# A change to a kernel

A Trainium2 kernel in Tile for eight cores. Each change is traced through the code before it is run; then its result is given, and at the end why.

## The inputs

From the reference program:

~~~python
D_MODEL = 1024
BATCH = 1
SEQ = 1024
DEPTH = 1
CONV_CH = D_MODEL // 2
CONV_K = 3
N_HEADS = 8
HEAD_DIM = (D_MODEL // 2) // N_HEADS
N_KV_HEADS = 2
GQA = N_HEADS // N_KV_HEADS
N_BRANCH = 3
CMP_BLOCK = 32
CMP_STRIDE = 16
CMP_HIDDEN = 256
SEL_BLOCK = 64
SEL_TOP = 16
WINDOW = 512
Q_BLOCK = 128
D_FF = ((8 * D_MODEL // 3 + 255) // 256) * 256
NORM_EPS = 1e-6
kernel_name = "hymba_conv_nsa_alibi_block"
_drawn_inputs = setup_float32
def setup_float32(seed: int = 0) -> dict:
    key = jax.random.key(0)
    ks = jax.random.split(key, 20)
    nrm = jax.random.normal
    d_in = sum(_proj_sizes())
    f = jnp.float32
    return {
        "x": nrm(ks[0], (BATCH, SEQ, D_MODEL), f),
        "norm1_g": 1.0 + 0.1 * nrm(ks[1], (DEPTH, D_MODEL), f),
        "w_in": nrm(ks[2], (DEPTH, D_MODEL, d_in), f) * D_MODEL ** -0.5,
        "conv_w": nrm(ks[3], (DEPTH, CONV_K, CONV_CH), f) * CONV_K ** -0.5,
        "k_cmp_pos": 0.1 * nrm(ks[4], (DEPTH, CMP_BLOCK, HEAD_DIM), f),
        "k_cmp_w1": nrm(ks[5], (DEPTH, CMP_BLOCK * HEAD_DIM, CMP_HIDDEN), f) * (CMP_BLOCK * HEAD_DIM) ** -0.5,
        "k_cmp_w2": nrm(ks[6], (DEPTH, CMP_HIDDEN, HEAD_DIM), f) * CMP_HIDDEN ** -0.5,
        "v_cmp_pos": 0.1 * nrm(ks[7], (DEPTH, CMP_BLOCK, HEAD_DIM), f),
        "v_cmp_w1": nrm(ks[8], (DEPTH, CMP_BLOCK * HEAD_DIM, CMP_HIDDEN), f) * (CMP_BLOCK * HEAD_DIM) ** -0.5,
        "v_cmp_w2": nrm(ks[9], (DEPTH, CMP_HIDDEN, HEAD_DIM), f) * CMP_HIDDEN ** -0.5,
        "gn_conv_g": 1.0 + 0.1 * nrm(ks[10], (DEPTH, CONV_CH), f),
        "gn_nsa_g": 1.0 + 0.1 * nrm(ks[11], (DEPTH, N_HEADS * HEAD_DIM), f),
        "w_out": nrm(ks[12], (DEPTH, CONV_CH + N_HEADS * HEAD_DIM, D_MODEL), f) * (CONV_CH + N_HEADS * HEAD_DIM) ** -0.5,
        "norm2_g": 1.0 + 0.1 * nrm(ks[13], (DEPTH, D_MODEL), f),
        "w_gate": nrm(ks[14], (DEPTH, D_MODEL, D_FF), f) * D_MODEL ** -0.5,
        "w_up": nrm(ks[15], (DEPTH, D_MODEL, D_FF), f) * D_MODEL ** -0.5,
        "w_down": nrm(ks[16], (DEPTH, D_FF, D_MODEL), f) * D_FF ** -0.5,
        "norm_f_g": 1.0 + 0.1 * nrm(ks[17], (D_MODEL,), f),
    }
def setup_float32(seed=0):
    import zlib
    import numpy as np
    out = dict(_drawn_inputs(seed))
    spreads = {}
    factors = {'k_cmp_pos': 8.0}
    for name, (base, spread) in spreads.items():
        noise = np.random.default_rng([zlib.crc32(name.encode()), seed]).standard_normal(out[name].shape)
        drawn = base * np.exp(spread * noise) if base else spread * noise
        out[name] = __import__('jax').numpy.asarray(drawn.astype(out[name].dtype))
    for name, factor in factors.items():
        out[name] = (out[name] * factor).astype(out[name].dtype)
    return out
def setup_inputs():
    return {k: jnp.asarray(v).astype(jnp.bfloat16) for k, v in setup_float32(0).items()}
~~~

## The kernel

This version passes the check below.

~~~python
import numpy as np
import ml_dtypes
import concourse.bass as bass
from concourse import mybir
from concourse.libnrt import PhysicalAddress
from concourse.masks import make_identity
from concourse.replica_groups import get_dma_mask_from_physical, logical_to_physical_core_id
AF = mybir.ActivationFunctionType
ALU = mybir.AluOpType
AX = mybir.AxisListType
BF = mybir.dt.bfloat16
F32 = mybir.dt.float32
GROUPS = [list(range(8))]
NEG = -1e30
GC = 0.7978845608028654
EPS = 1e-6
def input_shard_spec():
    return {
        "k_cmp_w1": (None, None, ("core_a", "core_b", "hbm")),
        "v_cmp_w1": (None, None, ("core_a", "core_b", "hbm")),
        "w_gate": (None, None, "hbm"),
        "w_up": (None, None, "hbm"),
        "w_down": (None, "hbm", None),
    }
def _to(arm, r):
    base = arm.logical - arm.logical % 8
    phys = logical_to_physical_core_id(base + r, arm.node_id_4)
    mask = get_dma_mask_from_physical(arm.pa.phys, phys)
    return dict(pid=PhysicalAddress.from_phys(phys).pnc, routing_id=arm.pa.rid, dma_engine_mask=mask)
def _landed(arm, senders):
    base = arm.logical - arm.logical % 8
    to = logical_to_physical_core_id(base + arm.logical % 8, arm.node_id_4)
    return sum(bin(get_dma_mask_from_physical(logical_to_physical_core_id(base + r, arm.node_id_4), to)).count("1")
               for r in senders)
def _tables():
    j = np.arange(1024)
    kc = np.stack([np.ones(1024), 32.0 * (j // 32), j % 32, np.ones(1024), np.ones(1024)])
    qc = np.zeros((8, 4, 1024))
    for h in range(8):
        s = 2.0 ** -(h + 1)
        qc[h] = np.stack([np.full(1024, s), np.full(1024, s), -s * 32.0 * (j // 32), -s * (j % 32)])
    ce = 16 * np.arange(63) + 31
    kcc = np.stack([np.ones(63), 32.0 * (ce // 32), ce % 32, np.ones(63), np.ones(63)])
    a = np.arange(128)
    mu = np.where(a[None, :] > a[:, None], NEG, 0.0)
    mw = np.where(a[None, :] <= a[:, None], NEG, 0.0)
    t = np.arange(1024)
    mc = np.where(ce[None, :] > t[:, None], NEG, 0.0)
    mcq = mc.reshape(8, 128, 63).transpose(1, 0, 2).reshape(128, 504)
    masks = np.concatenate([mu, mu.T, mw, mw.T, mcq], axis=1)
    hm = np.ones((8, 2))
    hm[0] = 0.0
    c = lambda v: np.ascontiguousarray(v).astype(ml_dtypes.bfloat16)
    return c(kc), c(qc), c(kcc), c(masks), c(mc.T), np.ascontiguousarray(hm).astype(np.float32)
def kernel(tc, ins, outs):
    nc = tc.nc
    out = outs[0]
    kc_np, qc_np, kcc_np, masks_np, mct_np, hm_np = _tables()
    t_kc = nc.inline_tensor(kc_np, name="t_kc")
    t_qc = nc.inline_tensor(qc_np, name="t_qc")
    t_kcc = nc.inline_tensor(kcc_np, name="t_kcc")
    t_masks = nc.inline_tensor(masks_np, name="t_masks")
    t_mct = nc.inline_tensor(mct_np, name="t_mct")
    t_hm = nc.inline_tensor(hm_np, name="t_hm")
    w_in = ins["w_in"][0].rearrange("(k p) c -> p k c", p=128)
    w_out = ins["w_out"][0].rearrange("(k p) c -> p k c", p=128)
    w_gate = ins["w_gate"][0].rearrange("(k p) c -> p k c", p=128)
    w_up = ins["w_up"][0].rearrange("(k p) c -> p k c", p=128)
    w_down = ins["w_down"][0].rearrange("(k p) c -> p k c", p=128)
    with tc.sbuf_pool(name="sb", bufs=1) as sb, tc.sbuf_pool(name="wk", bufs=2) as wk, \
            tc.psum_pool(name="pp", bufs=2) as pp:
        def ps_a(name, dt=F32, shape=None):
            return pp.tile(shape or [128, 512], dt, name=name, tag="pa", bufs=3)
        def ps_b(name, dt=F32, shape=None):
            return pp.tile(shape or [128, 512], dt, name=name, tag="pb", bufs=2)
        def ps_o(name, dt=F32, shape=None):
            return pp.tile(shape or [128, 512], dt, name=name, tag="po", bufs=1)
        def sml(name, dt=F32, shape=None):
            return pp.tile(shape or [128, 512], dt, name=name, tag="sml", bufs=1)
        def mid(name, dt=F32, shape=None):
            return pp.tile(shape or [128, 512], dt, name=name, tag="mid", bufs=1)
        def wslot(name, tag, shape=None):
            return sb.tile(shape or [128, 8, 512], BF, name=name, tag=tag)
        pid = nc.sync.partition_id()
        DC, DR = mybir.DependencyClass, mybir.DependencyReason
        def hold(ins_, on, cls=DC.Sync):
            tc.add_manual_dep(ins_.ins, on.ins.name, mybir.DependencyInfo(cls, DR.DATA), reason="load order")
        def ld(dst, src, on=None):
            d = nc.sync.dma_start(out=dst, in_=src)
            if on is not None:
                hold(d, on)
            return d
        E = mybir.EngineType
        order = tc.manual_schedule(engines={E.PE, E.Activation, E.DVE, E.SP})
        order.__enter__()
        warm = sb.tile([128, 512], BF, name="warm")
        nc.vector.memset(warm[:], 0.0)
        half_c = sb.tile([128, 1], F32, name="half_c")
        nc.vector.memset(half_c[:], -0.5)
        ones = sb.tile([128, 1], BF, name="ones")
        nc.vector.memset(ones[:], 1.0)
        x_sb = sb.tile([128, 1024], BF, name="x_sb", tag="t8")
        ld(x_sb[:], ins["x"][0, bass.ds(pid * 128, 128), :])
        wkv = sb.tile([128, 8, 792], BF, name="wkv", tag="B")
        wq = wslot("wq", "A")
        for half in range(2):
            ld(wkv[:, half * 4:half * 4 + 4], w_in[:, half * 4:half * 4 + 4, 2048:2840])
        vec2 = sb.tile([44, 128], BF, name="vec2")
        ld(vec2[0:12, :], ins["conv_w"].rearrange("o k (r f) -> (o k r) f", f=128))
        ld(vec2[12:28, :], ins["k_cmp_pos"].rearrange("o (r a) d -> (o r) (a d)", a=2))
        ld(vec2[28:44, :], ins["v_cmp_pos"].rearrange("o (r a) d -> (o r) (a d)", a=2))
        for half in range(2):
            ld(wq[:, half * 4:half * 4 + 4], w_in[:, half * 4:half * 4 + 4, 1536:2048])
        qas = {b: sb.tile([69, 1024], BF, name="qa" + b) for b in "swc"}
        kas = {b: sb.tile([69, 1024], BF, name="ka" + b) for b in "sw"}
        kac = sb.tile([69, 63], BF, name="kac")
        for b in "swc":
            ld(qas[b][65:69, :], t_qc[bass.ds(pid, 1)].rearrange("o r t -> (o r) t"))
        for b in "sw":
            ld(kas[b][64:69, :], t_kc[:, :])
        ld(kac[64:69, :], t_kcc[:, :])
        xh = sb.tile([2, 1024], BF, name="xh", tag="t2")
        hoff = nc.sync.snap((pid * 128 + 1022) % 1024)
        ld(xh[:], ins["x"][0, bass.ds(hoff, 2), :])
        hm = sb.tile([2, 1], F32, name="hm")
        ld(hm[:], t_hm[bass.ds(pid, 1), :].rearrange("o t -> t o"))
        vecs = sb.tile([24, 128], BF, name="vecs")
        nc.scalar.dma_start(out=vecs[0:8, :], in_=ins["norm1_g"].rearrange("o (r f) -> (o r) f", f=128))
        nc.scalar.dma_start(out=vecs[8:16, :], in_=ins["norm2_g"].rearrange("o (r f) -> (o r) f", f=128))
        nc.scalar.dma_start(out=vecs[16:20, :], in_=ins["gn_conv_g"].rearrange("o (r f) -> (o r) f", f=128))
        nc.scalar.dma_start(out=vecs[20:24, :], in_=ins["gn_nsa_g"].rearrange("o (r f) -> (o r) f", f=128))
        wact = sb.tile([128, 1], F32, name="wact")
        nc.scalar.activation(wact[:], warm[:, 0:1], AF.Exp)
        idt = sb.tile([128, 128], BF, name="idt")
        make_identity(nc, idt[:])
        vx = sb.tile([128, 8, 134], BF, name="vx", tag="t7")
        nc.gpsimd.memset(vx[:], 1.0)
        for b in "swc":
            nc.gpsimd.memset(qas[b][64:65, :], 0.0)
        vac = sb.tile([63, 65], BF, name="vac")
        nc.gpsimd.memset(vac[:, 64:65], 1.0)
        w1 = {kind: sb.tile([128, 16, 32], BF, name="w1" + kind) for kind in ("k", "v")}
        w2 = {kind: sb.tile([32, 8, 64], BF, name="w2" + kind) for kind in ("k", "v")}
        masks = sb.tile([128, 1016], BF, name="masks")
        mU, mUT, mW, mWT = (masks[:, i * 128:(i + 1) * 128] for i in range(4))
        mC = masks[:, 512:1016]
        mCT = sb.tile([63, 1024], BF, name="mCT")
        def rstd(ss, n, width, name):
            ms = sb.tile([n, 1], F32, name=name + "_ms")
            nc.gpsimd.tensor_scalar(ms[:], ss, 1.0 / width, EPS, op0=ALU.mult, op1=ALU.add)
            r = sb.tile([n, 1], F32, name=name + "_r")
            nc.gpsimd.tensor_tensor(r[:], ms[:], half_c[0:n], op=ALU.pow)
            return r
        wps = mid("wps")
        for _ in range(30):
            nc.tensor.matmul(wps[:, 0:256], warm[:, 0:128], warm[:, 0:256], start=True, stop=True)
        junk = sb.tile([128, 1024], BF, name="junk")
        ss1 = sb.tile([128, 1], F32, name="ss1")
        nc.scalar.activation(junk[:], x_sb[:], AF.Square, accum_out=ss1[:])
        r1 = rstd(ss1[:], 128, 1024, "n1")
        u = sb.tile([128, 1024], BF, name="u", tag="t3")
        nc.vector.tensor_scalar(u[:], x_sb[:], r1[:], None, op0=ALU.mult)
        pv = sml("pv", BF, [128, 24])
        nc.tensor.transpose(pv[:], vecs[:], idt[0:24, 0:24])
        vT = sb.tile([128, 24], F32, name="vT")
        nc.vector.tensor_copy(vT[:], pv[:])
        g1T, g2T, gcT, gnT = vT[:, 0:8], vT[:, 8:16], vT[:, 16:20], vT[:, 20:24]
        uT = sb.tile([128, 8, 130], BF, name="uT")
        ptrs = [ps_a("ptr", BF, [128, 4, 128]) for _ in range(2)]
        for k in range(8):
            nc.tensor.transpose(ptrs[k // 4][:, k % 4], u[:, k * 128:(k + 1) * 128], idt[:])
        nc.vector.tensor_tensor(uT[:, 0:4, 2:130], ptrs[0][:], g1T[:, 0:4].unsqueeze(2).to_broadcast([128, 4, 128]), op=ALU.mult)
        for k in range(4, 8):
            nc.scalar.activation(uT[:, k, 2:130], ptrs[1][:, k - 4], AF.Copy, scale=g1T[:, k:k + 1])
        xoff = [256, 512, 0, 128]
        cx = sb.tile([128, 4, 64], BF, name="cx")
        qx = sb.tile([64, 8, 128], BF, name="qx", tag="t6")
        kx = sb.tile([64, 8, 2, 128], BF, name="kx", tag="t4")
        rhs = lambda k: uT[:, k, 2:130]
        for a in (2, 3, 0, 1):
            pk = ps_a("pk", F32, [128, 128])
            for k in range(8):
                nc.tensor.matmul(pk[:], wkv[:, k, xoff[a]:xoff[a] + 128], rhs(k), start=k == 0, stop=k == 7)
            cp = nc.vector.tensor_copy if a in (2, 1) else nc.scalar.copy
            for h in range(2):
                hs = slice(h * 64, h * 64 + 64)
                if a < 2:
                    cp(kx[:, 4 * h:4 * h + 4, a], pk[hs].unsqueeze(1).to_broadcast([64, 4, 128]))
                else:
                    ev = pk[hs].rearrange("p (t e) -> p e t", e=2)
                    cp(cx[0:64, (a - 2) * 2 + h], ev[:, 0])
                    cxe = cp(cx[64:128, (a - 2) * 2 + h], ev[:, 1])
        for kind in ("k", "v"):
            ld(w1[kind][:], ins[kind + "_cmp_w1"][0].rearrange("(j p) c -> p j c", p=128), on=cxe)
        ck = sb.tile([128, 4, 8, 64], BF, name="ck", tag="t5")
        ckr = sb.tile([128, 8, 256], BF, name="ckr", tag="t9")
        with tc.collective(replica_groups=GROUPS, shared_outs=[ckr[:]], sems=1, stream="c") as cc:
            (s0,) = cc.sems
            cc.remote_dma_broadcast_einops(ckr[:], cx[:].rearrange("p a t -> p (a t)"), remote_sem=s0, repeat="R p f -> S p R f")
            cc.wait_inc(s0, 16, acquire=[ckr[:]])
        pvn = ps_b("pvn", F32, [128, 512])
        for k in range(8):
            nc.tensor.matmul(pvn[:, 0:128], rhs(k), wkv[:, k, 384:512], start=k == 0, stop=k == 7)
        for k in range(8):
            nc.tensor.matmul(pvn[:, 128:280], rhs(k), wkv[:, k, 640:792], start=k == 0, stop=k == 7)
        sg = sb.tile([128, 24], F32, name="sg")
        nc.scalar.activation(sg[:], pvn[:, 256:280], AF.Tanh, scale=0.5)
        for h in range(2):
            for b in range(2):
                nc.scalar.copy(vx[:, 4 * h:4 * h + 4, b * 65:b * 65 + 64],
                               pvn[:, b * 128 + h * 64:b * 128 + h * 64 + 64].unsqueeze(1).to_broadcast([128, 4, 64]))
        nc.vector.tensor_scalar(vx[:, :, 130:133], sg[:].rearrange("p (s b) -> p s b", b=3), 0.5, 0.5, op0=ALU.mult, op1=ALU.add)
        pqs = [ps_b("pq0", F32, [128, 2, 128]), mid("pq1", F32, [128, 2, 128])]
        for s in range(4):
            for k in range(8):
                nc.tensor.matmul(pqs[s // 2][:, s % 2], wq[:, k, s * 128:s * 128 + 128], rhs(k), start=k == 0, stop=k == 7)
        for e in range(2):
            nc.vector.tensor_scalar(qx[:, e:4:2], pqs[0][e * 64:e * 64 + 64], 0.125, None, op0=ALU.mult)
        for e in range(2):
            qxe = nc.scalar.activation(qx[:, 4 + e:8:2], pqs[1][e * 64:e * 64 + 64], AF.Copy, scale=0.125)
        ld(masks[:], t_masks[:, :], on=qxe)
        ld(mCT[:], t_mct[:, :])
        for kind in ("k", "v"):
            ld(w2[kind][:], ins[kind + "_cmp_w2"][0].rearrange("(r p) c -> p r c", p=32))
        vr = sb.tile([128, 8, 134], BF, name="vr")
        rt = lambda ap: ap.rearrange("p (r t) -> p r t", t=128)
        with tc.collective(replica_groups=GROUPS, shared_outs=[vr[:], qas["s"][:], kas["s"][:], kas["w"][:]], sems=4, stream="a") as cc:
            s0, s1, s2, s3 = cc.sems
            P2P = "R p S f -> S p R f"
            cc.remote_dma_broadcast_einops(rt(kas["s"][0:64, :]), kx[:, :, 0], remote_sem=s0, rearrange=P2P)
            cc.remote_dma_broadcast_einops(rt(kas["w"][0:64, :]), kx[:, :, 1], remote_sem=s1, rearrange=P2P)
            cc.remote_dma_broadcast_einops(vr[:], vx[:], remote_sem=s2, rearrange=P2P)
            cc.remote_dma_broadcast_einops(rt(qas["s"][0:64, :]), qx[:], remote_sem=s3, rearrange=P2P)
            cc.wait_inc(s0, 16, acquire=[kas["s"][:]])
            cc.wait_inc(s1, 16, acquire=[kas["w"][:]])
            cc.wait_inc(s2, 16, acquire=[vr[:]])
            xw = cc.wait_inc(s3, 16, acquire=[qas["s"][:]])
        pv2 = sml("pv2", BF, [128, 44])
        nc.tensor.transpose(pv2[:], vec2[:], idt[0:44, 0:44])
        cwT = sb.tile([128, 12], F32, name="cwT")
        nc.vector.tensor_copy(cwT[:], pv2[:, 0:12])
        posT = sb.tile([128, 32], BF, name="posT")
        nc.vector.tensor_copy(posT[:], pv2[:, 12:44])
        for a in range(4):
            nc.vector.tensor_copy(ck[:, a], ckr[:, :, a * 64:a * 64 + 64])
        ckf = ck[:].rearrange("p a r t -> p a (r t)")
        cb = sb.tile([32, 2], F32, name="cb")
        pb = ps_a("pb", F32, [32, 2])
        for ki, kind in enumerate(("k", "v")):
            for j in range(16):
                nc.tensor.matmul(pb[:, ki:ki + 1], w1[kind][:, j], posT[:, ki * 16 + j:ki * 16 + j + 1], start=j == 0, stop=j == 15)
        nc.vector.tensor_copy(cb[:], pb[:])
        ph = ps_a("ph", F32, [32, 4, 63])
        for ki, kind in enumerate(("k", "v")):
            for j in range(16):
                nc.tensor.matmul(ph[:, ki * 2:ki * 2 + 2], w1[kind][:, j], ckf[:, ki * 2:ki * 2 + 2, j:j + 497:8], start=j == 0, stop=j == 15)
        gt = [sb.tile([32, 4, 63], F32, name=f"gt{q}") for q in range(3)]
        hv, h2, h3 = gt
        for ki in range(2):
            nc.scalar.activation(hv[:, ki * 2:ki * 2 + 2], ph[:, ki * 2:ki * 2 + 2], AF.Identity, bias=cb[:, ki:ki + 1])
        nc.vector.tensor_tensor(h2[:], hv[:], hv[:], op=ALU.mult)
        nc.vector.tensor_scalar(h3[:], h2[:], 0.044715, 1.0, op0=ALU.mult, op1=ALU.add)
        nc.vector.tensor_tensor(h2[:], h3[:], hv[:], op=ALU.mult)
        nc.scalar.activation(h3[:], h2[:], AF.Tanh, scale=GC)
        hsb = sb.tile([32, 2, 2, 63], BF, name="hsb")
        nc.vector.scalar_tensor_tensor(hsb[:].rearrange("p k h n -> p (k h) n"), h3[:], 1.0, hv[:], op0=ALU.add, op1=ALU.mult)
        hx = sb.tile([32, 8, 2, 63], BF, name="hx")
        for h in range(2):
            nc.vector.tensor_copy(hx[:, 4 * h:4 * h + 4], hsb[:, :, h].unsqueeze(1).to_broadcast([32, 4, 2, 63]))
        hr = sb.tile([32, 8, 126], BF, name="hr")
        with tc.collective(replica_groups=GROUPS, shared_outs=[hr[:]], sems=1, stream="c") as cc:
            (s0,) = cc.sems
            cc.remote_dma_broadcast_einops(hr[:], hx[:].rearrange("p s k n -> p s (k n)"), remote_sem=s0, rearrange="R p S f -> S p R f")
            cc.wait_inc(s0, 16, acquire=[hr[:]])
        nc.gpsimd.tensor_copy(qas["w"][0:64, :], qas["s"][0:64, :])
        nc.gpsimd.tensor_copy(qas["c"][0:64, :], qas["s"][0:64, :])
        def halo():
            ssh = sb.tile([2, 1], F32, name="ssh")
            nc.scalar.activation(junk[0:2], xh[:], AF.Square, accum_out=ssh[:])
            rh = rstd(ssh[:], 2, 1024, "nh")
            rhm = sb.tile([2, 1], F32, name="rhm")
            nc.vector.tensor_tensor(rhm[:], rh[:], hm[:], op=ALU.mult)
            uh = sb.tile([2, 1024], BF, name="uh", tag="t1")
            nc.vector.tensor_scalar(uh[:], xh[:], rhm[:], None, op0=ALU.mult)
            pth = sml("pth", BF, [128, 8, 2])
            for k in range(8):
                nc.tensor.transpose(pth[:, k], uh[:, k * 128:(k + 1) * 128], idt[0:2, 0:2])
            nc.vector.tensor_tensor(uT[:, :, 0:2], pth[:], g1T.unsqueeze(2).to_broadcast([128, 8, 2]), op=ALU.mult)
        def cmp_kv():
            pkc = sml("pkc", F32, [64, 63])
            for r in range(8):
                nc.tensor.matmul(pkc[:], w2["k"][:, r], hr[:, r, 0:63], start=r == 0, stop=r == 7)
            last = nc.vector.tensor_scalar(kac[0:64, :], pkc[:], 0.5, None, op0=ALU.mult)
            pvc = mid("pvc", F32, [63, 64])
            for r in range(8):
                nc.tensor.matmul(pvc[:], hr[:, r, 63:126], w2["v"][:, r], start=r == 0, stop=r == 7)
            nc.vector.tensor_scalar(vac[:, 0:64], pvc[:], 0.5, None, op0=ALU.mult)
            return last
        o_x = sb.tile([128, 2, 8, 64], BF, name="o_x", tag="t6")
        o_acc = sb.tile([128, 8, 64], F32, name="o_acc", tag="t2")
        gcol = {"s": 131, "w": 132, "c": 130}
        vcol = {"s": 0, "w": 65}
        def add_group(i0, b, po, mode):
            isl = slice(i0, i0 + 4)
            pos = wk.tile([128, 4, 65], F32, name="pos", bufs=2)
            nc.scalar.copy(pos[:], po[:])
            rec = wk.tile([128, 4], F32, name="rec", bufs=4)
            if b == "c":
                nc.vector.tensor_scalar(rec[:], pos[:, :, 64], 1e-30, None, op0=ALU.max)
                nc.vector.reciprocal(rec[:], rec[:])
            else:
                nc.vector.reciprocal(rec[:], pos[:, :, 64])
            cf = wk.tile([128, 4], F32, name="cf", bufs=4)
            nc.vector.tensor_tensor(cf[:], rec[:], vr[:, isl, gcol[b]], op=ALU.mult)
            cfb = cf[:].unsqueeze(2).to_broadcast([128, 4, 64])
            if mode == "first":
                nc.gpsimd.tensor_tensor(o_acc[:, isl], pos[:, :, 0:64], cfb, op=ALU.mult)
            elif mode == "mid":
                tmp = wk.tile([128, 4, 64], F32, name="tmp", bufs=2)
                nc.gpsimd.tensor_tensor(tmp[:], pos[:, :, 0:64], cfb, op=ALU.mult)
                nc.gpsimd.tensor_tensor(o_acc[:, isl], tmp[:], o_acc[:, isl], op=ALU.add)
            else:
                tmp = wk.tile([128, 4, 64], F32, name="tmp", bufs=2)
                nc.vector.tensor_tensor(tmp[:], pos[:, :, 0:64], cfb, op=ALU.mult)
                for t in range(2):
                    two = lambda ap: ap.unsqueeze(2).to_broadcast([128, 2, 2, 64])
                    nc.vector.tensor_tensor(o_x[:, t, i0:i0 + 4].rearrange("p (a e) f -> p a e f", e=2),
                                            two(tmp[:, t::2]), two(o_acc[:, i0 + t:i0 + 4:2]), op=ALU.add)
        def keys(b, i):
            return list(range(0 if b == "s" else max(0, i - 4), i + 1))
        maxes = {}
        probs = {}
        def stage_a(b, i):
            qt = qas[b][:, i * 128:(i + 1) * 128]
            js = keys(b, i)
            n = len(js) * 128
            nch = (n + 511) // 512
            nm = wk.tile([128, 1], BF, name="nm", bufs=6)
            part = wk.tile([128, 2], F32, name="part", bufs=4) if nch > 1 else None
            for c in range(nch):
                c0, cw = c * 512, min(512, n - c * 512)
                k0 = js[0] * 128 + c0
                ps = ps_a("ps")
                extra = []
                if c == nch - 1:
                    extra.append((cw - 128, mU))
                if c == 0 and b == "w" and i >= 4:
                    extra.append((0, mW))
                for ei, (eo, em) in enumerate(extra):
                    nc.tensor.matmul(ps[:, eo:eo + 128], idt[:], em, start=ei == 0, stop=False, skip_group_check=True)
                nc.tensor.matmul(ps[:, 0:cw], qt, kas[b][:, k0:k0 + cw], start=not extra, stop=True, skip_group_check=True)
                if nch == 1:
                    nc.vector.tensor_reduce(nm[:], ps[:, 0:cw], axis=AX.X, op=ALU.max, negate=True)
                else:
                    nc.vector.tensor_reduce(part[:, c:c + 1], ps[:, 0:cw], axis=AX.X, op=ALU.max, negate=True)
            if nch > 1:
                nc.vector.tensor_tensor(nm[:], part[:, 0:1], part[:, 1:2], op=ALU.min)
            maxes[b, i] = nm
        def put_max(b, i):
            pr = sml("pr", F32, [65, 128])
            nc.tensor.matmul(pr[64:65, :], maxes[b, i][:], idt[:], start=True, stop=True)
            nc.scalar.copy(qas[b][64:65, i * 128:(i + 1) * 128], pr[64:65, :])
        def stage_b(b, i):
            qt = qas[b][:, i * 128:(i + 1) * 128]
            js = keys(b, i)
            pe = wk.tile([128, 1024], BF, name="pe", tag="b2", bufs=6)
            probs[b, i] = pe
            for c in range(0, len(js), 4):
                jc = js[c:c + 4]
                pt = ps_b("pt")
                for jj, j in enumerate(jc):
                    em = mUT if j == i else (mWT if (b == "w" and j == i - 4) else None)
                    dst = pt[:, jj * 128:(jj + 1) * 128]
                    nc.tensor.matmul(dst, kas[b][:, j * 128:(j + 1) * 128], qt, start=True, stop=em is None)
                    if em is not None:
                        nc.tensor.matmul(dst, idt[:], em, start=False, stop=True)
                nc.scalar.activation(pe[:, c * 128:(c + len(jc)) * 128], pt[:, 0:len(jc) * 128], AF.Exp)
        def stage_c(b, i, po):
            js = keys(b, i)
            pe = probs[b, i]
            for jj, j in enumerate(js):
                nc.tensor.matmul(po[:, i % 4], pe[:, jj * 128:(jj + 1) * 128], vr[:, j, vcol[b]:vcol[b] + 65],
                                 start=jj == 0, stop=jj == len(js) - 1)
        wc = {}
        for ci, nm_ in enumerate(("cc", "ch", "cb")):
            wc[nm_] = wslot("w" + nm_, "CDE"[ci])
            c0 = {"cb": 0, "cc": 512, "ch": 1024}[nm_]
            for hf in range(2):
                ld(wc[nm_][:, hf * 4:hf * 4 + 4], w_in[:, hf * 4:hf * 4 + 4, c0:c0 + 512], on=xw if ci + hf == 0 else None)
        yg = sb.tile([128, 4, 128], BF, name="yg")
        ysq = sb.tile([128, 4, 128], BF, name="ysq")
        conv_ps = {}
        def conv_mm(c, bi):
            if bi == 0:
                conv_ps[c] = mid("pc", F32, [128, 390])
            nm_ = ("cc", "ch", "cb")[bi]
            for k in range(8):
                nc.tensor.matmul(conv_ps[c][:, bi * 130:bi * 130 + 130], wc[nm_][:, k, c * 128:(c + 1) * 128], uT[:, k, :], start=k == 0, stop=k == 7)
        def conv_ew(c):
            pc = conv_ps[c]
            ccs = wk.tile([128, 260], F32, name="ccs", tag="b2", bufs=6)
            nc.vector.tensor_copy(ccs[:, 0:130], pc[:, 0:130])
            nc.vector.tensor_tensor(ccs[:, 130:260], ccs[:, 0:130], pc[:, 130:260], op=ALU.mult)
            uu = ccs[:, 130:260]
            t0 = wk.tile([128, 3, 128], F32, name="t0", tag="b2", bufs=6)
            nc.vector.tensor_scalar(t0[:, 0], uu[:, 0:128], cwT[:, c:c + 1], None, op0=ALU.mult)
            for q in (1, 2):
                nc.vector.scalar_tensor_tensor(t0[:, q], uu[:, q:q + 128], cwT[:, 4 * q + c:4 * q + c + 1], t0[:, q - 1], op0=ALU.mult, op1=ALU.add)
            y = ccs[:, 0:128]
            nc.vector.tensor_tensor(y, t0[:, 2], pc[:, 262:390], op=ALU.mult)
            nc.gpsimd.tensor_tensor(ysq[:, c], y, y, op=ALU.mult)
            nc.gpsimd.tensor_scalar(yg[:, c], y, gcT[:, c:c + 1], None, op0=ALU.mult)
        co = sb.tile([128, 1024], BF, name="co", tag="t1")
        rcs = []
        def conv_stat():
            pss = sml("pss", F32, [128, 1])
            for c in range(4):
                nc.tensor.matmul(pss[:], ysq[:, c], ones[:], start=c == 0, stop=c == 3)
            ssc = sb.tile([128, 1], F32, name="ssc")
            nc.vector.tensor_copy(ssc[:], pss[:])
            rcs.append(rstd(ssc[:], 128, 512, "nc"))
        def conv_out(d):
            pco = mid("pco")
            for c in range(4):
                nc.tensor.matmul(pco[:], yg[:, c], woc[:, c, d * 512:(d + 1) * 512], start=c == 0, stop=c == 3)
            nc.scalar.activation(co[:, d * 512:(d + 1) * 512], pco[:], AF.Copy, scale=rcs[0][:])
        nmc = sb.tile([128, 8], BF, name="nmc")
        pec = sb.tile([63, 1024], BF, name="pec", tag="t8")
        def cmp_a():
            psc = ps_a("psc", F32, [128, 504])
            nc.tensor.matmul(psc[:], idt[:], mC, start=True, stop=False, skip_group_check=True)
            for i in range(8):
                nc.tensor.matmul(psc[:, i * 63:(i + 1) * 63], qas["c"][:, i * 128:(i + 1) * 128], kac[:], start=False, stop=True, skip_group_check=True)
            mxc = sb.tile([128, 8], F32, name="mxc")
            nc.vector.tensor_reduce(mxc[:], psc[:].rearrange("p (i n) -> p i n", n=63), axis=AX.X, op=ALU.max)
            nc.vector.tensor_scalar(nmc[:], mxc[:], -1e29, -1.0, op0=ALU.max, op1=ALU.mult)
        def cmp_max(hf):
            pr = sml("prc", F32, [65, 512])
            for i in range(4):
                nc.tensor.matmul(pr[64:65, i * 128:(i + 1) * 128], nmc[:, hf * 4 + i:hf * 4 + i + 1], idt[:], start=True, stop=True)
            nc.scalar.copy(qas["c"][64:65, hf * 512:hf * 512 + 512], pr[64:65, :])
        def cmp_b(hf):
            sl = slice(hf * 512, hf * 512 + 512)
            ptc = ps_b("ptc", F32, [63, 512])
            nc.tensor.matmul(ptc[:], kac[:], qas["c"][:, sl], start=True, stop=False, skip_group_check=True)
            nc.tensor.matmul(ptc[:], idt[0:63, 0:63], mCT[:, sl], start=False, stop=True, skip_group_check=True)
            nc.scalar.activation(pec[:, sl], ptc[:], AF.Exp)
        def cmp_c(hf, mode):
            po = ps_o("poc", F32, [128, 4, 65])
            for i in range(4):
                nc.tensor.matmul(po[:, i], pec[:, (hf * 4 + i) * 128:(hf * 4 + i + 1) * 128], vac[:], start=True, stop=True)
            add_group(hf * 4, "c", po, mode)
        units = [("s", i) for i in (7, 6, 5, 4)] + [("w", i) for i in (7, 6, 5, 4)] + \
                [("s", i) for i in (3, 2, 1, 0)] + [("w", i) for i in (3, 2, 1, 0)]
        pos_ = {}
        def do_c(n):
            b, i = units[n]
            if n % 4 == 0:
                pos_[n // 4] = ps_o("po", F32, [128, 4, 65])
            stage_c(b, i, pos_[n // 4])
            if n % 4 == 3:
                add_group(i // 4 * 4, b, pos_[n // 4], ("first", "mid", "first", "last")[n // 4])
        LA = 3
        stage_a(*units[0])
        stage_a(*units[1])
        halo()
        stage_a(*units[2])
        put_max(*units[0])
        for n in range(16):
            if n + LA < 16:
                stage_a(*units[n + LA])
            if n + 1 < 16:
                put_max(*units[n + 1])
            if n >= 1:
                do_c(n - 1)
            if n == 3:
                ldev = cmp_kv()
                woc = wslot("woc", "F", [128, 4, 1024])
                ld(woc[:], w_out[:, 0:4], on=ldev)
                won = wslot("won", "G", [128, 4, 1024])
                ld(won[:], w_out[:, 4:8])
                x2 = sb.tile([128, 2, 1024], BF, name="x2")
                ld(x2[:], ins["x"][0, bass.ds((pid // 2) * 256, 256), :].rearrange("(s p) d -> p s d", p=128))
                wgt = sb.tile([128, 8, 1408], BF, name="wgt")
                wut = sb.tile([128, 8, 1408], BF, name="wut")
                wds = [sb.tile([128, 4, 1024], BF, name="wd0", tag="A"), sb.tile([128, 4, 1024], BF, name="wd1", tag="B")]
                gf = sb.tile([128, 1024], BF, name="gf", tag="t3")
                for wt, wsrc in ((wgt, w_gate), (wut, w_up)):
                    ld(wt[:, :, 0:512], wsrc[:, :, 0:512])
            if n == 8:
                cmp_a()
            if n in (9, 10):
                cmp_max(n - 9)
            if 4 <= n < 16:
                conv_mm((n - 4) // 3, (n - 4) % 3)
                if (n - 4) % 3 == 2:
                    conv_ew((n - 4) // 3)
            stage_b(*units[n])
            if n in (10, 11):
                cmp_b(n - 10)
            if n == 12:
                cmp_c(1, "last")
                cmp_c(0, "mid")
        do_c(15)
        conv_stat()
        conv_out(0)
        conv_out(1)
        o_r = sb.tile([128, 2, 8, 64], BF, name="o_r", tag="t7")
        co2 = sb.tile([128, 2, 1024], BF, name="co2", tag="t4")
        with tc.collective(replica_groups=GROUPS, shared_outs=[o_r[:], co2[:]], sems=3, stream="o") as cc:
            s0, s1, s2 = cc.sems
            for t, st in ((0, s0), (1, s2)):
                cc.remote_dma_broadcast_einops(o_r[:, t], o_x[:, t], remote_sem=st, rearrange="R p S f -> S p R f")
            for arm in tc.SwitchCoreId([E.Pool], n=256):
                r = arm.logical % 8
                for q in (r ^ 1, r):
                    cc.remote_dma(co2[:, r % 2], co[:], remote_sem=s1, **_to(arm, q))
            cc.wait_inc(s0, 16, acquire=[o_r[:, 0]])
            cc.wait_inc(s2, 16, acquire=[o_r[:, 1]])
            cc.wait_inc(s1, 32, acquire=[co2[:]])
        hb = sb.tile([128, 2, 1024], F32, name="hb", tag="E")
        for t in range(2):
            nc.gpsimd.tensor_tensor(hb[:, t], co2[:, t], x2[:, t], op=ALU.add)
        ov = o_r[:].rearrange("p s r f -> p s (r f)")
        h = sb.tile([128, 2, 1024], F32, name="h", tag="F")
        u2T = sb.tile([128, 8, 256], BF, name="u2T", tag="t5")
        outp = {}
        def out_proj(t):
            ssn = sb.tile([128, 1], F32, name=f"ssn{t}")
            sq = nc.scalar.activation(junk[:, 0:512], ov[:, t], AF.Square, accum_out=ssn[:])
            pot = ps_a("pot", BF, [128, 4, 128])
            for c in range(4):
                nc.tensor.transpose(pot[:, c], ov[:, t, c * 128:(c + 1) * 128], idt[:])
            oT = wk.tile([128, 4, 128], BF, name="oT")
            nc.vector.tensor_tensor(oT[:], pot[:], gnT.unsqueeze(2).to_broadcast([128, 4, 128]), op=ALU.mult)
            rn = rstd(ssn[:], 128, 512, f"nn{t}")
            ss2 = sb.tile([128, 2], F32, name=f"ss2{t}")
            for d in range(2):
                ds_ = slice(d * 512, (d + 1) * 512)
                pno = ps_b("pno")
                for c in range(4):
                    nc.tensor.matmul(pno[:], oT[:, c], won[:, c, ds_], start=c == 0, stop=c == 3)
                nc.vector.scalar_tensor_tensor(h[:, t, ds_], pno[:], rn[:], hb[:, t, ds_], op0=ALU.mult, op1=ALU.add)
                nc.scalar.activation(junk[:, ds_], h[:, t, ds_], AF.Square, accum_out=ss2[:, d:d + 1])
            ss2s = sb.tile([128, 1], F32, name=f"ss2s{t}")
            nc.vector.tensor_tensor(ss2s[:], ss2[:, 0:1], ss2[:, 1:2], op=ALU.add)
            r2 = rstd(ss2s[:], 128, 1024, f"n2{t}")
            u2 = wk.tile([128, 1024], BF, name="u2", tag="b2", bufs=6)
            nc.vector.tensor_scalar(u2[:], h[:, t], r2[:], None, op0=ALU.mult)
            outp[t] = u2
            return sq
        def u2_turn(t):
            u2 = outp[t]
            for hf in range(2):
                pu2 = ps_a("pu2", BF, [128, 4, 128])
                for k in range(4):
                    nc.tensor.transpose(pu2[:, k], u2[:, (hf * 4 + k) * 128:(hf * 4 + k + 1) * 128], idt[:])
                ks = slice(hf * 4, hf * 4 + 4)
                if hf:
                    nc.vector.tensor_tensor(u2T[:, ks, t * 128:(t + 1) * 128], pu2[:], g2T[:, ks].unsqueeze(2).to_broadcast([128, 4, 128]), op=ALU.mult)
                else:
                    for k in range(4):
                        nc.scalar.activation(u2T[:, k, t * 128:(t + 1) * 128], pu2[:, k], AF.Copy, scale=g2T[:, k:k + 1])
        act = sb.tile([128, 11, 256], BF, name="act")
        CH = ((0, 4), (4, 4), (8, 3))
        def gate_up(t, q):
            f0, nf = CH[q]
            tk = slice(t * 128, t * 128 + 128)
            cw = nf * 128
            pg = ps_a("pg")
            pu = ps_b("pu")
            for dst, wt in ((pg, wgt), (pu, wut)):
                for f in range(nf):
                    for k in range(8):
                        nc.tensor.matmul(dst[:, f * 128:(f + 1) * 128], wt[:, k, (f0 + f) * 128:(f0 + f + 1) * 128], u2T[:, k, tk], start=k == 0, stop=k == 7)
            th = wk.tile([128, 512], F32, name="th", tag="b2", bufs=6)
            nc.scalar.activation(th[:, 0:cw], pg[:, 0:cw], AF.Tanh, scale=0.5)
            sl_ = wk.tile([128, 512], F32, name="sl_", tag="b2", bufs=6)
            nc.vector.scalar_tensor_tensor(sl_[:, 0:cw], th[:, 0:cw], 1.0, pg[:, 0:cw], op0=ALU.add, op1=ALU.mult)
            nc.vector.tensor_tensor(act[:, f0:f0 + nf, tk], sl_[:, 0:cw].rearrange("p (a b) -> p a b", b=128),
                                    pu[:, 0:cw].rearrange("p (a b) -> p a b", b=128), op=ALU.mult)
        gots = sb.tile([128, 2, 1024], BF, name="gots", tag="t9")
        def down(t):
            mine = wk.tile([128, 1024], F32, name="mine", tag="f4", bufs=2)
            part = wk.tile([128, 1024], BF, name="part_dn", tag="b2", bufs=6)
            tk = slice(t * 128, t * 128 + 128)
            pds = [sml("pd"), mid("pd2")]
            with tc.collective(replica_groups=GROUPS, shared_outs=[gots[:, t]], sems=2, stream=f"d{t}") as cc:
                for d in range(2):
                    ds_ = slice(d * 512, (d + 1) * 512)
                    for f in range(11):
                        nc.tensor.matmul(pds[d][:], act[:, f, tk], wds[f // 4][:, f % 4, ds_], start=f == 0, stop=f == 10)
                    nc.scalar.activation(part[:, ds_], pds[d][:], AF.Copy, scale=0.5)
                    nc.vector.scalar_tensor_tensor(mine[:, ds_], pds[d][:], 0.5, h[:, t, ds_], op0=ALU.mult, op1=ALU.add)
                    for arm in tc.SwitchCoreId([E.Pool], n=256):
                        cc.remote_dma(gots[:, t, ds_], part[:, ds_], remote_sem=cc.sems[d], **_to(arm, arm.logical % 8 ^ 1))
                for d in range(2):
                    cc.wait_inc(cc.sems[d], 16, acquire=[gots[:, t, d * 512:(d + 1) * 512]])
            return mine
        allos = [sb.tile([128, 4, 1024], BF, name=f"allo{t}", tag="CD"[t]) for t in range(2)]
        def finish(t, mine):
            hf_ = wk.tile([128, 1024], F32, name="hf_", tag="f4", bufs=2)
            ss3 = sb.tile([128, 2], F32, name=f"ss3{t}")
            for d in range(2):
                ds_ = slice(d * 512, (d + 1) * 512)
                nc.vector.tensor_tensor(hf_[:, ds_], mine[:, ds_], gots[:, t, ds_], op=ALU.add)
                nc.scalar.activation(junk[:, ds_], hf_[:, ds_], AF.Square, accum_out=ss3[:, d:d + 1])
            ss3s = sb.tile([128, 1], F32, name=f"ss3s{t}")
            nc.vector.tensor_tensor(ss3s[:], ss3[:, 0:1], ss3[:, 1:2], op=ALU.add)
            r3 = rstd(ss3s[:], 128, 1024, f"n3{t}")
            fin = wk.tile([128, 1024], BF, name="fin", tag="b2", bufs=6)
            nc.vector.scalar_tensor_tensor(fin[:], hf_[:], r3[:], gf[:], op0=ALU.mult, op1=ALU.mult)
            allo = allos[t]
            with tc.collective(replica_groups=GROUPS, shared_outs=[allo[:]], sems=1, stream=f"g{t}") as cc:
                (s0,) = cc.sems
                for arm in tc.SwitchCoreId([E.Pool], n=256):
                    r = arm.logical % 8
                    if r % 2 == t:
                        cc.remote_dma(allo[:, r // 2], fin[:], remote_sem=s0, **_to(arm, 0))
                    else:
                        cc.wait_entry_barrier(synchronizes=[allo[:]])
                    if r == 0:
                        cc.wait_inc(s0, _landed(arm, range(t, 8, 2)), acquire=[allo[:]])
            nc.sync.dma_start(out=out[0].rearrange("(r s p) f -> s p r f", p=128, s=2)[t], in_=allo[:])
        for t in range(2):
            nc.gpsimd.memset(allos[t][:], 0.0)
        got_o = out_proj(0)
        out_proj(1)
        for c0, cw in ((512, 512), (1024, 384)):
            for wt, wsrc in ((wgt, w_gate), (wut, w_up)):
                ld(wt[:, :, c0:c0 + cw], wsrc[:, :, c0:c0 + cw], on=got_o if c0 == 512 else None)
        wds.append(sb.tile([128, 4, 1024], BF, name="wd2", tag="G"))
        for q in range(3):
            ld(wds[q][:, 0:min(4, 11 - 4 * q)], w_down[:, 4 * q:min(11, 4 * q + 4)])
        ld(gf[:], ins["norm_f_g"][:].partition_broadcast(128))
        u2_turn(0)
        gate_up(0, 0)
        u2_turn(1)
        gate_up(0, 1)
        gate_up(0, 2)
        mg = down(0)
        gate_up(1, 0)
        gate_up(1, 1)
        finish(0, mg)
        gate_up(1, 2)
        mg = down(1)
        finish(1, mg)
        order.__exit__(None, None, None)
~~~

## The check

Each version is built for the chip and then run in the instruction-level simulator with its race detector on. The run must end, and the outputs must be finite and agree with the reference within bounds. A version can fail by a data race, a semaphore race, a deadlock, NaN or inf, wrong values, a read of memory that it has not written, or a refusal by the build. The simulator fills memory that was never written with NaN and refuses most reads of bytes that still belong to an earlier tile. Tile gives a tile its slot at its first write; tiles of one tag take their slots in the order in which the code first writes them, while other ready work may be reordered; a deadlock over slots is found when the kernel is built. The race detector takes semaphore waits and drains, with what follows from them, as order. Queue order serves between TensorE's matmuls and transposes, except in the row-tile case below; on another engine it does not order a compute instruction's write after an earlier compute instruction's read, whatever the distance. It also counts as data races, when nothing orders them, two engines on one PSUM bank and 32-partition quadrant, reads included; two matmuls from different row tiles of one tiling mode into one bank and quadrant; and two Pool instructions in which different Q7 cores both read or both write the same 16 partitions, the cores being counted from each operand's start partition. A wait on an engine's compute instruction covers its earlier compute instructions. Most reads of SBUF or PSUM bytes last written under another tensor's name are refused, padding included.

## Change 1, to the kernel above

~~~diff
--- before.py
+++ after.py
@@ -109,11 +109,16 @@
         ld(vec2[0:12, :], ins["conv_w"].rearrange("o k (r f) -> (o k r) f", f=128))
         ld(vec2[12:28, :], ins["k_cmp_pos"].rearrange("o (r a) d -> (o r) (a d)", a=2))
         ld(vec2[28:44, :], ins["v_cmp_pos"].rearrange("o (r a) d -> (o r) (a d)", a=2))
+        w1 = {kind: sb.tile([128, 16, 32], BF, name="w1" + kind) for kind in ("k", "v")}
+        for kind in ("k", "v"):
+            ld(w1[kind][:], ins[kind + "_cmp_w1"][0].rearrange("(j p) c -> p j c", p=128))
         for half in range(2):
             ld(wq[:, half * 4:half * 4 + 4], w_in[:, half * 4:half * 4 + 4, 1536:2048])
-        qas = {b: sb.tile([69, 1024], BF, name="qa" + b) for b in "swc"}
-        kas = {b: sb.tile([69, 1024], BF, name="ka" + b) for b in "sw"}
-        kac = sb.tile([69, 63], BF, name="kac")
+        qas = {b: sb.tile([128, 1024], BF, name="qa" + b) for b in "swc"}
+        kas = {b: sb.tile([128, 1024], BF, name="ka" + b) for b in "sw"}
+        kac = sb.tile([128, 63], BF, name="kac")
+        for one in (*kas.values(), *qas.values(), kac):
+            nc.vector.memset(one[64:128, :], 0.0)
         for b in "swc":
             ld(qas[b][65:69, :], t_qc[bass.ds(pid, 1)].rearrange("o r t -> (o r) t"))
         for b in "sw":
@@ -135,11 +140,8 @@
         make_identity(nc, idt[:])
         vx = sb.tile([128, 8, 134], BF, name="vx", tag="t7")
         nc.gpsimd.memset(vx[:], 1.0)
-        for b in "swc":
-            nc.gpsimd.memset(qas[b][64:65, :], 0.0)
         vac = sb.tile([63, 65], BF, name="vac")
         nc.gpsimd.memset(vac[:, 64:65], 1.0)
-        w1 = {kind: sb.tile([128, 16, 32], BF, name="w1" + kind) for kind in ("k", "v")}
         w2 = {kind: sb.tile([32, 8, 64], BF, name="w2" + kind) for kind in ("k", "v")}
         masks = sb.tile([128, 1016], BF, name="masks")
         mU, mUT, mW, mWT = (masks[:, i * 128:(i + 1) * 128] for i in range(4))
@@ -190,8 +192,7 @@
                     ev = pk[hs].rearrange("p (t e) -> p e t", e=2)
                     cp(cx[0:64, (a - 2) * 2 + h], ev[:, 0])
                     cxe = cp(cx[64:128, (a - 2) * 2 + h], ev[:, 1])
-        for kind in ("k", "v"):
-            ld(w1[kind][:], ins[kind + "_cmp_w1"][0].rearrange("(j p) c -> p j c", p=128), on=cxe)
+        ld(masks[:, 0:512], t_masks[:, 0:512], on=cxe)
         ck = sb.tile([128, 4, 8, 64], BF, name="ck", tag="t5")
         ckr = sb.tile([128, 8, 256], BF, name="ckr", tag="t9")
         with tc.collective(replica_groups=GROUPS, shared_outs=[ckr[:]], sems=1, stream="c") as cc:
@@ -218,10 +219,6 @@
             nc.vector.tensor_scalar(qx[:, e:4:2], pqs[0][e * 64:e * 64 + 64], 0.125, None, op0=ALU.mult)
         for e in range(2):
             qxe = nc.scalar.activation(qx[:, 4 + e:8:2], pqs[1][e * 64:e * 64 + 64], AF.Copy, scale=0.125)
-        ld(masks[:], t_masks[:, :], on=qxe)
-        ld(mCT[:], t_mct[:, :])
-        for kind in ("k", "v"):
-            ld(w2[kind][:], ins[kind + "_cmp_w2"][0].rearrange("(r p) c -> p r c", p=32))
         vr = sb.tile([128, 8, 134], BF, name="vr")
         rt = lambda ap: ap.rearrange("p (r t) -> p r t", t=128)
         with tc.collective(replica_groups=GROUPS, shared_outs=[vr[:], qas["s"][:], kas["s"][:], kas["w"][:]], sems=4, stream="a") as cc:
@@ -258,22 +255,23 @@
         hv, h2, h3 = gt
         for ki in range(2):
             nc.scalar.activation(hv[:, ki * 2:ki * 2 + 2], ph[:, ki * 2:ki * 2 + 2], AF.Identity, bias=cb[:, ki:ki + 1])
-        nc.vector.tensor_tensor(h2[:], hv[:], hv[:], op=ALU.mult)
-        nc.vector.tensor_scalar(h3[:], h2[:], 0.044715, 1.0, op0=ALU.mult, op1=ALU.add)
-        nc.vector.tensor_tensor(h2[:], h3[:], hv[:], op=ALU.mult)
-        nc.scalar.activation(h3[:], h2[:], AF.Tanh, scale=GC)
-        hsb = sb.tile([32, 2, 2, 63], BF, name="hsb")
-        nc.vector.scalar_tensor_tensor(hsb[:].rearrange("p k h n -> p (k h) n"), h3[:], 1.0, hv[:], op0=ALU.add, op1=ALU.mult)
-        hx = sb.tile([32, 8, 2, 63], BF, name="hx")
-        for h in range(2):
-            nc.vector.tensor_copy(hx[:, 4 * h:4 * h + 4], hsb[:, :, h].unsqueeze(1).to_broadcast([32, 4, 2, 63]))
-        hr = sb.tile([32, 8, 126], BF, name="hr")
-        with tc.collective(replica_groups=GROUPS, shared_outs=[hr[:]], sems=1, stream="c") as cc:
-            (s0,) = cc.sems
-            cc.remote_dma_broadcast_einops(hr[:], hx[:].rearrange("p s k n -> p s (k n)"), remote_sem=s0, rearrange="R p S f -> S p R f")
-            cc.wait_inc(s0, 16, acquire=[hr[:]])
         nc.gpsimd.tensor_copy(qas["w"][0:64, :], qas["s"][0:64, :])
         nc.gpsimd.tensor_copy(qas["c"][0:64, :], qas["s"][0:64, :])
+        hsb = sb.tile([32, 2, 2, 63], BF, name="hsb")
+        hx = sb.tile([32, 8, 2, 63], BF, name="hx")
+        hr = sb.tile([32, 8, 126], BF, name="hr")
+        def gelu():
+            nc.vector.tensor_tensor(h2[:], hv[:], hv[:], op=ALU.mult)
+            nc.vector.tensor_scalar(h3[:], h2[:], 0.044715, 1.0, op0=ALU.mult, op1=ALU.add)
+            nc.vector.tensor_tensor(h2[:], h3[:], hv[:], op=ALU.mult)
+            nc.scalar.activation(h3[:], h2[:], AF.Tanh, scale=GC)
+            nc.vector.scalar_tensor_tensor(hsb[:].rearrange("p k h n -> p (k h) n"), h3[:], 1.0, hv[:], op0=ALU.add, op1=ALU.mult)
+            for h in range(2):
+                nc.vector.tensor_copy(hx[:, 4 * h:4 * h + 4], hsb[:, :, h].unsqueeze(1).to_broadcast([32, 4, 2, 63]))
+            with tc.collective(replica_groups=GROUPS, shared_outs=[hr[:]], sems=1, stream="c") as cc:
+                (s0,) = cc.sems
+                cc.remote_dma_broadcast_einops(hr[:], hx[:].rearrange("p s k n -> p s (k n)"), remote_sem=s0, rearrange="R p S f -> S p R f")
+                cc.wait_inc(s0, 16, acquire=[hr[:]])
         def halo():
             ssh = sb.tile([2, 1], F32, name="ssh")
             nc.scalar.activation(junk[0:2], xh[:], AF.Square, accum_out=ssh[:])
@@ -382,11 +380,15 @@
                 nc.tensor.matmul(po[:, i % 4], pe[:, jj * 128:(jj + 1) * 128], vr[:, j, vcol[b]:vcol[b] + 65],
                                  start=jj == 0, stop=jj == len(js) - 1)
         wc = {}
+        ld(masks[:, 512:1016], t_masks[:, 512:1016], on=xw)
+        ld(mCT[:], t_mct[:, :])
+        for kind in ("k", "v"):
+            ld(w2[kind][:], ins[kind + "_cmp_w2"][0].rearrange("(r p) c -> p r c", p=32))
         for ci, nm_ in enumerate(("cc", "ch", "cb")):
             wc[nm_] = wslot("w" + nm_, "CDE"[ci])
             c0 = {"cb": 0, "cc": 512, "ch": 1024}[nm_]
             for hf in range(2):
-                ld(wc[nm_][:, hf * 4:hf * 4 + 4], w_in[:, hf * 4:hf * 4 + 4, c0:c0 + 512], on=xw if ci + hf == 0 else None)
+                ld(wc[nm_][:, hf * 4:hf * 4 + 4], w_in[:, hf * 4:hf * 4 + 4, c0:c0 + 512])
         yg = sb.tile([128, 4, 128], BF, name="yg")
         ysq = sb.tile([128, 4, 128], BF, name="ysq")
         conv_ps = {}
@@ -462,10 +464,10 @@
                 add_group(i // 4 * 4, b, pos_[n // 4], ("first", "mid", "first", "last")[n // 4])
         LA = 3
         stage_a(*units[0])
+        gelu()
         stage_a(*units[1])
-        halo()
+        put_max(*units[0])
         stage_a(*units[2])
-        put_max(*units[0])
         for n in range(16):
             if n + LA < 16:
                 stage_a(*units[n + LA])
@@ -491,36 +493,40 @@
                 cmp_a()
             if n in (9, 10):
                 cmp_max(n - 9)
-            if 4 <= n < 16:
-                conv_mm((n - 4) // 3, (n - 4) % 3)
-                if (n - 4) % 3 == 2:
-                    conv_ew((n - 4) // 3)
+            if n == 1:
+                halo()
+            if 2 <= n < 14:
+                conv_mm((n - 2) // 3, (n - 2) % 3)
+                if (n - 2) % 3 == 2:
+                    conv_ew((n - 2) // 3)
             stage_b(*units[n])
+            if n == 14:
+                conv_stat()
+            if n == 15:
+                conv_out(0)
+                conv_out(1)
             if n in (10, 11):
                 cmp_b(n - 10)
             if n == 12:
                 cmp_c(1, "last")
                 cmp_c(0, "mid")
         do_c(15)
-        conv_stat()
-        conv_out(0)
-        conv_out(1)
         o_r = sb.tile([128, 2, 8, 64], BF, name="o_r", tag="t7")
         co2 = sb.tile([128, 2, 1024], BF, name="co2", tag="t4")
         with tc.collective(replica_groups=GROUPS, shared_outs=[o_r[:], co2[:]], sems=3, stream="o") as cc:
             s0, s1, s2 = cc.sems
-            for t, st in ((0, s0), (1, s2)):
-                cc.remote_dma_broadcast_einops(o_r[:, t], o_x[:, t], remote_sem=st, rearrange="R p S f -> S p R f")
             for arm in tc.SwitchCoreId([E.Pool], n=256):
                 r = arm.logical % 8
                 for q in (r ^ 1, r):
                     cc.remote_dma(co2[:, r % 2], co[:], remote_sem=s1, **_to(arm, q))
+            for t, st in ((0, s0), (1, s2)):
+                cc.remote_dma_broadcast_einops(o_r[:, t], o_x[:, t], remote_sem=st, rearrange="R p S f -> S p R f")
+            cc.wait_inc(s1, 32, acquire=[co2[:]])
             cc.wait_inc(s0, 16, acquire=[o_r[:, 0]])
             cc.wait_inc(s2, 16, acquire=[o_r[:, 1]])
-            cc.wait_inc(s1, 32, acquire=[co2[:]])
         hb = sb.tile([128, 2, 1024], F32, name="hb", tag="E")
-        for t in range(2):
-            nc.gpsimd.tensor_tensor(hb[:, t], co2[:, t], x2[:, t], op=ALU.add)
+        nc.vector.tensor_tensor(hb[:, 0], co2[:, 0], x2[:, 0], op=ALU.add)
+        nc.gpsimd.tensor_tensor(hb[:, 1], co2[:, 1], x2[:, 1], op=ALU.add)
         ov = o_r[:].rearrange("p s r f -> p s (r f)")
         h = sb.tile([128, 2, 1024], F32, name="h", tag="F")
         u2T = sb.tile([128, 8, 256], BF, name="u2T", tag="t5")
@@ -622,8 +628,6 @@
                     if r == 0:
                         cc.wait_inc(s0, _landed(arm, range(t, 8, 2)), acquire=[allo[:]])
             nc.sync.dma_start(out=out[0].rearrange("(r s p) f -> s p r f", p=128, s=2)[t], in_=allo[:])
-        for t in range(2):
-            nc.gpsimd.memset(allos[t][:], 0.0)
         got_o = out_proj(0)
         out_proj(1)
         for c0, cw in ((512, 512), (1024, 384)):
@@ -637,6 +641,8 @@
         gate_up(0, 0)
         u2_turn(1)
         gate_up(0, 1)
+        for t in range(2):
+            nc.vector.memset(allos[t][:], 0.0)
         gate_up(0, 2)
         mg = down(0)
         gate_up(1, 0)
~~~

### Trace

1. The diff, hunk by hunk.
 - `w1` tiles and their two loads move up, before `wq`, with no `on=`.
 - `qas`, `kas`, `kac` grow from 69 to 128 partitions; six DVE memsets zero `one[64:128, :]`.
 - The Pool memsets of `qas[b][64:65]` and the old `w1` line go.
 - The `w1` load after `cxe` becomes `ld(masks[:, 0:512], ..., on=cxe)`.
 - The loads of `masks`, `mCT`, `w2` after `qxe` go; `masks[:, 512:1016]`, `mCT`, `w2` come back ahead of the `wc` loads, with `on=xw` on the first.
 - The gelu and the `hr` collective (stream "c", one semaphore) become `gelu()`, called after `stage_a(*units[0])`.
 - `put_max(*units[0])` comes before `stage_a(*units[2])`; `halo()` (tags `t1`, `t2`, PSUM `sml`) moves to n = 1.
 - `conv_mm`/`conv_ew` (PSUM `mid`) run at n = 2 to 13 rather than 4 to 15; `conv_stat` (`sml`) at n = 14; `conv_out` (`mid`) at n = 15.
 - Collective "o": the `co2` sends and the wait on `s1` come first. `hb[:, 0]` goes to DVE.
 - The `allos` memsets move from Pool to DVE, after `gate_up(0, 1)`.

2. The taller operands. `qt = qas[b][:, ...]` now contracts 128 rows. Who writes rows 69 to 127? The new memset, under the same name. Rows 65:69 of `qas`, 64:69 of `kas` and `kac` are then loaded by SP, a write after a write that Tile tracks. Rows 0:64 come from the collective, the Pool copies, and `cmp_kv` for `kac`. Row 64 of `qas` is 0 until `put_max`, as `stage_a` needs. Zero times zero adds nothing. The memset starts at partition 64 and covers two whole quadrants. Bytes per partition do not grow, because the Bass allocator reserves a tile's bytes on all 128 partitions. Closed.

3. The loads. `w1` is read by `pb` and `ph`, later in the code. `mU`, `mUT`, `mW`, `mWT` occupy columns 0 to 511, loaded by the first piece; `mC` is 512:1016, read first in `cmp_a` at n = 8. `w2` is read at n = 3, `mCT` at n = 10. Does `on=xw` close a loop on SP? `xw` is the wait of collective "a", whose inputs `kx`, `vx`, `qx` rest on `wkv`, `wq`, `x_sb`, all earlier on SP. Closed.

4. `gelu()`. It reads `hv`, filled by ACT before the call, and writes `h2`, `h3`, `hsb`, `hx`. The first reader of `hr` is `cmp_kv` at n = 3, after the call. Between the calls, `stage_a(*units[0])` puts PE matmuls and DVE reduces ahead; those need `qas["s"]`, `kas["s"]`, `masks`, all earlier. No loop there.

5. `halo()` at n = 1. The loop order is `stage_a(*units[4])`, `put_max(*units[2])`, `do_c(0)`, `halo()`, `stage_b(*units[1])`. `pth` takes `sml` after `pr` of unit 2, whose last reader is an earlier ACT copy. `xh` (tag `t2`) is read at n = 1; `o_acc`, same tag, is first written by `add_group` in `do_c(3)` at n = 4. `uh` (`t1`) precedes `co` at n = 15. `uT[:, :, 0:2]` is written at n = 1, before `conv_mm` at n = 2. Closed.

6. The `mid` slot. `mid` has `bufs=1`. Its tiles in the loop are `pc` (`if bi == 0: conv_ps[c] = mid("pc", ...)`), `pvc` in `cmp_kv`, and `pco`. The new trips are:
 - n = 2: (n−2)//3 = 0, bi = 0. Eight matmuls first write `pc` for c = 0, so it takes the slot.
 - n = 3: `if n == 3: ldev = cmp_kv()` stands ahead of the conv lines. `cmp_kv` issues the `pkc` matmuls, then `nc.tensor.matmul(pvc[:], hr[:, r, 63:126], ...)`, the first write of `pvc`. After that comes `conv_mm(0, 1)`, writing `pc` columns 130:260.
 - n = 4: `conv_mm(0, 2)` writes columns 260:390, then `conv_ew(0)` reads `pc`.
 Is `pc` free when `pvc` wants the slot? Its release rests on all its accessors, and the last is `nc.vector.tensor_tensor(y, t0[:, 2], pc[:, 262:390], op=ALU.mult)` at n = 4. That needs the matmuls of n = 3 and n = 4.

7. Can PE run those matmuls ahead of `pvc`? The code opens `tc.manual_schedule(engines={E.PE, E.Activation, E.DVE, E.SP})` and closes it at the end, so PE keeps the written order. The `pvc` matmuls stand in front of `conv_mm(0, 1)` and `conv_mm(0, 2)`. So `pvc` waits for the release of `pc`, and the release waits for PE instructions queued behind `pvc`. This is a cycle with no escape. One tag hands out slots in the order of first writes: `pc`(0), then `pvc`.

8. Could another bank serve? The tags take 3 (`pa`) + 2 (`pb`) + 1 (`po`) + 1 (`sml`) + 1 (`mid`) = 8 banks; the Trainium skill's page on PSUM gives 8 banks per partition, and `bufs=1` fixes `mid` at one. In the code before the change, `pvc` at n = 3 was read by its DVE evacuation before `pc` began at n = 4, so the two never overlapped. The change shifts conv by two trips without moving `cmp_kv` from n = 3.

9. Later conv trips. c = 1 takes `mid` at n = 5 after `conv_ew(0)` at n = 4; c = 3 starts at n = 11 and ends at n = 13; `pco` follows at n = 15. `pss` takes `sml` at n = 14, after `pr` of unit 15 has been copied. Those are consistent by themselves.

10. The tail. `co` is written at n = 15 before the "o" sends. `co2` is acquired through `wait_inc(s1, 32)` before both `hb` adds; DVE and Pool write different halves of `hb`. `hb` (tag `E`) follows `wcb`, last read at n = 13. The `allos` memsets take tags `C` and `D`, free after conv, and precede `finish(0, mg)`. No fault there.

11. Weighing. The only fault found is the `mid` cycle of steps 6 and 7: `pc` for c = 0 is held open from n = 2 to n = 4, and `pvc` needs the single slot at n = 3 in a fixed PE order. It does not depend on timing, and a deadlock over slots is found when the kernel is built. The forecast is a deadlock, ahead of any run.

Verdict before the run: it deadlocks (chance of passing: 3 in 100).

### Result

The version deadlocked.

~~~text
concourse.bass_interp.DeadlockException: Deadlock detected!
Tile pvc_671 (needed by I-672, InstMatmult from kernel.py::294) is waiting for a slot of tag 'mid' of pool 'pp' (bufs=1); all of that tag's slots are held by pc_620.
If the tiles on a line above must be live at the same time, raise bufs= for their tag or give some of them another tag.
Core 0, ins I-673, InstMatmult from kernel.py::294 deadlocked waiting for instruction I-672, InstMatmult from kernel.py::294 to start in instruction I-673
Core 0, ins I-674, InstMatmult from kernel.py::294 deadlocked waiting for instruction I-673, InstMatmult from kernel.py::294 to start in instruction I-674
Core 0, ins I-680, InstTensorScalarPtr from kernel.py::295 deadlocked waiting for instruction I-679, InstMatmult from kernel.py::294 to complete in instruction I-680
Core 0, ins I-694, InstMatmult from kernel.py::400 deadlocked waiting for instruction I-679, InstMatmult from kernel.py::294 to start in instruction I-694
Core 0, ins I-695, InstMatmult from kernel.py::400 deadlocked waiting for instruction I-694, InstMatmult from concourse/kernels
~~~

## Trying a fix

Steps 6 and 7 found it: `pvc_671`, wanted by I-672, waits in tag `mid` (bufs=1) behind `pc_620`, whose remaining matmuls follow on PE. The message is cut after I-695. The early convolution can stay if `pvc` uses `sml`, which only completed uses precede.

~~~diff
--- before.py
+++ after.py
@@ -290,5 +290,5 @@
                 nc.tensor.matmul(pkc[:], w2["k"][:, r], hr[:, r, 0:63], start=r == 0, stop=r == 7)
             last = nc.vector.tensor_scalar(kac[0:64, :], pkc[:], 0.5, None, op0=ALU.mult)
-            pvc = mid("pvc", F32, [63, 64])
+            pvc = sml("pvc", F32, [63, 64])
             for r in range(8):
                 nc.tensor.matmul(pvc[:], hr[:, r, 63:126], w2["v"][:, r], start=r == 0, stop=r == 7)
~~~

At n = 3 `pr` of unit 4 has its ACT copy queued and `pkc` its DVE evacuation before `pvc` is written, so `sml` turns over; `pr` of unit 5 follows the `vac` write. `mid` then holds only `pc` until `pco`. The count stays at eight banks. The remaining risk is a second fault behind the build deadlock, in the moved collectives or the taller operands; none was found. Chance of passing: 86 in 100.

The patched version passed the check.

The run confirms that `pvc` in `sml` removes the slot cycle and that the rest of change 1 passes with it; the patched version was not run on a chip. The patch cures the fault and keeps the early convolution. It gives up some overlap: the `pvc` matmuls now wait until DVE has read `pkc` into `kac`, and the `pr` matmul of unit 5 waits until DVE has read `pvc` into `vac`.

## Why change 1 failed

A tile holds its slot from its first write until its last access. With `bufs=1`, neither this last access nor anything it needs may stand, on an engine kept in written order, behind the first write of the tag's next tile. The rule comes from the check's text and from `tc.manual_schedule`, which lists `E.PE`. Before the change, `conv_mm` began at n = 4, after `cmp_kv()` at n = 3 had written and evacuated `pvc`.

On a chip. The build stops while the instructions are being ordered, so no program exists and nothing reaches a chip.

The trace in hindsight. The forecast was right. Steps 6 and 7 decided it and hold. Step 8's bank count, 3 + 2 + 1 + 1 + 1 = 8, holds too and is unchanged in the patched version.

Steps 2 to 5 and 10 found no fault in the taller operands, the moved loads, `gelu()`, `halo()` and the reordered "o" collective. The patched version keeps all of those, so its run settles these doubts together as far as the check goes, though none was tested alone. Step 9's view of c = 1 to 3 and `pco` on `mid`, and of `pss` on `sml`, is settled the same way.

To carry over. When work is moved between trips of a manually ordered loop, list for each single-slot tag, in SBUF as in PSUM, the first write and last access of every tile, and check that no other tile of that tag is first written between them on an engine the open tile still needs.
